# A change to a kernel

A Trainium2 kernel in raw Bass. Each change is traced through the code before it is run; then its result is given, and at the end why.

## The inputs

From the reference program:

~~~python
D_MODEL = 1024
BATCH = 1
SEQ = 256
DEPTH = 2
CTX_LEN = 256
GRID_W = 64
POOL_WIDTH = 512
POOL_WINDOWS = (2, 4, 8, 16)
POOL_GROUPS = len(POOL_WINDOWS)
POOL_GC = POOL_WIDTH // POOL_GROUPS
N_HEADS = 4
HEAD_DIM = 64
V_DIM = 2 * HEAD_DIM
QK_WIDTH = N_HEADS * 2 * HEAD_DIM
ATTN_WIDTH = N_HEADS * V_DIM
MIX_WIDTH = POOL_WIDTH + ATTN_WIDTH
IN_WIDTH = POOL_WIDTH + 2 * QK_WIDTH + ATTN_WIDTH
ROT_AXIS = HEAD_DIM // 2
ROPE_BASE = 10000.0
D_FF = 4 * D_MODEL
Q_BLOCK = 128
N_ADA = 6
EPS = 1e-6
N_EVEN = (DEPTH + 1) // 2
N_ODD = DEPTH // 2
A_HEADS = 8
A_HEAD_DIM = 64
A_WIDTH = A_HEADS * A_HEAD_DIM
MOBA_BLOCK = 256
MOBA_TOPK = 3
Q_CHUNK = 64
ROPE_THETA = 10000.0
B_HEADS = 8
B_HEAD_K = 32
B_HEAD_V = 64
B_KEY_WIDTH = B_HEADS * B_HEAD_K
B_VAL_WIDTH = B_HEADS * B_HEAD_V
GLA_GATE_RANK = 16
GLA_GATE_NORM = 16.0
GLA_CHUNK = 64
MIX_WIDTH_2 = A_WIDTH + B_VAL_WIDTH
EVEN_PROJ = 3 * A_WIDTH + 2 * B_KEY_WIDTH + B_VAL_WIDTH + GLA_GATE_RANK + B_VAL_WIDTH
def setup_inputs(seed=0):
    out = dict(first_inputs(seed))
    for name, value in second_inputs(seed + 1).items():
        if name != "x":
            out[name + "_2"] = value
    return out
def setup_inputs(seed=0):
    import zlib
    import numpy as np
    out = dict(_drawn_inputs(seed))
    spreads = {}
    factors = {'g_mix': 3.302,
     'lam_q2': 2.757,
     'lam_k2': 3.224,
     'g_subln': 4.524,
     'ffn_norm_g_2': 5.909,
     'final_norm_g_2': 22.885,
     'ev_gla_norm_g_2': 3.064,
     'od_b_a_2': 200.0,
     'od_b_x_2': 200.0,
     'od_w_in_2': 26.432,
     'od_conv_w_2': 27.096,
     'od_conv_b_2': 64.0,
     'od_w_a_2': 64.0,
     'od_w_x_2': 64.0,
     'od_lambda_2': 64.0,
     'od_w_out_2': 26.504,
     'ffn_conv_b_2': 3.389}
    for name, (base, spread) in spreads.items():
        noise = np.random.default_rng([zlib.crc32(name.encode()), seed]).standard_normal(out[name].shape)
        drawn = base * np.exp(spread * noise) if base else spread * noise
        out[name] = __import__('jax').numpy.asarray(drawn.astype(out[name].dtype))
    for name, factor in factors.items():
        out[name] = (out[name] * factor).astype(out[name].dtype)
    return out
~~~

## The kernel

This version passes the check below. Parts that the changes do not touch are left out, as marked.

~~~python
import concourse.bass as bass
from concourse import mybir
from contextlib import ExitStack
import math
import numpy as np
F32 = mybir.dt.float32
F32R = mybir.dt.float32r
I32 = mybir.dt.int32
ALU = mybir.AluOpType
ACT = mybir.ActivationFunctionType
AX_X = mybir.AxisListType.X
P = 128
D = 1024
KT = D // P
SEQ = 256
ALLT = 2 * SEQ
# ... lines 17 to 20 left out
N_WOUT = [8, 52]
# ... lines 22 to 60 left out
def build_program(nc, w_stream, w_ada, x_in, vec_in, cst_in, pool_mats, gla_masks, w_pool, w_gk, w_gk2,
                  out):
    ctx = ExitStack()
    with ctx:
        base = (nc.sbuf_base + 31) // 32 * 32
        top = [base]
        def place(name, shape, dt=F32, at=None):
            size = 4
            for d in shape[1:]:
                size *= d
            if at is None:
                at = top[0]
                top[0] += size
            return nc.alloc_sbuf_tensor_at(name, shape, dt, offset=at)
        x = place("x", [P, KT, ALLT])
        h_hi = place("h_hi", [P, KT, ALLT], F32R)
        h_lo = place("h_lo", [P, KT, ALLT], F32R)
        g_base = top[0]
        g_hi = place("g_hi", [P, KT, ALLT], F32R)
        g_lo = place("g_lo", [P, KT, ALLT], F32R)
# ... lines 81 to 85 left out
        acc2 = place("acc2", [P, 2, ALLT])
        a_base = top[0]
        sq = place("sq", [P, 2, 2, ALLT])
# ... lines 89 to 92 left out
        wp = place("wp", [P, 2, 4, P])
# ... lines 94 to 98 left out
        KB = 1024
        ada_r = [place(f"ada_r{i}", [P, KT * CH], at=r_base + 8 * i * KB) for i in range(4)]
        ada_g = [place(f"ada_g{i}", [P, KT * CH], at=g_base + 8 * i * KB) for i in range(4)]
        qT = place("qT", [P, 4, ALLT], at=r_base)
        kT = place("kT", [P, 4, ALLT], at=r_base + 8 * KB)
        v_tok = place("v_tok", [P, 4, 512], at=r_base + 16 * KB)
        u_tok = place("u_tok", [P, 4, 512], at=r_base + 24 * KB)
        h_raw = place("h_raw", [P, 2, ALLT], at=r_base + 18 * KB)
        relu = place("relu", [P, 2, 2, ALLT], at=r_base + 16 * KB)
        relu2 = place("relu2", [P, 2, ALLT], at=r_base + 24 * KB)
# ... lines 109 to 127 left out
        xr = place("xr", [P, KT, SEQ], at=r_base + 8 * KB)
        rg_r = place("rg_r", [P, KT, SEQ], at=r_base + 16 * KB)
        rg_i = place("rg_i", [P, KT, SEQ], at=r_base + 24 * KB)
        prob = place("prob", [P, 2, 2, 512], at=g_base)
        wgt = place("wgt", [P, 2, 512], at=g_base + 8 * KB)
        wgtT = place("wgtT", [P, 2, 512], at=g_base + 12 * KB)
        o_sq = place("o_sq", [P, 512], at=g_base + 16 * KB)
        o_n = place("o_n", [P, 2, 512], at=g_base + 18 * KB)
        o_raw = place("o_raw", [P, 4, 512], at=g_base + 24 * KB)
        rope_tmp = place("rope_tmp", [P, 2, SEQ], at=g_base + 20 * KB)
        pool_y = place("pool_y", [P, 2, SEQ], at=g_base + 22 * KB)
        pmat = place("pmat", [P, 2, 4, SEQ], at=g_base + 24 * KB)
        y_out = place("y_out", [P, KT, SEQ], at=g_base)
        a_p = place("a_p", [P, 2, 4, SEQ], at=g_base)
        a_pT = place("a_pT", [P, 2, 4, P], at=g_base + 8 * KB)
        a_o = place("a_o", [P, 2, SEQ], at=g_base + 12 * KB)
        attn = place("attn", [P, 4, 2, 2, P], at=g_base)
        attnX = place("attnX", [P, 4, 2, P], at=g_base + 8 * KB)
        dec = place("dec", [P, 2, 2, SEQ], at=g_base + 16 * KB)
        gq = place("gq", [P, 2, 2, SEQ], at=g_base + 24 * KB)
        gk = place("gk", [P, 2, 2, SEQ], at=g_base + 28 * KB)
        b_o = place("b_o", [P, 512], at=g_base + 20 * KB)
        b_sq = place("b_sq", [P, 512], at=g_base + 22 * KB)
        b_raw = place("b_raw", [P, 4, P], at=g_base + 12 * KB)
        gl_e = place("gl_e", [P, 2, SEQ], at=g_base + 12 * KB)
        gl_z = place("gl_z", [P, 2, SEQ], at=g_base + 14 * KB)
        gmask = place("gmask", [P, 8, P], I32, at=a_base)
        xr_hi = place("xr_hi", [P, KT, SEQ], F32R, at=g_base)
        xr_lo = place("xr_lo", [P, KT, SEQ], F32R, at=g_base + 8 * KB)
        rg_a = place("rg_a", [P, KT, SEQ], at=g_base + 16 * KB)
        rg_t = place("rg_t", [P, KT, SEQ], at=g_base + 24 * KB)
        ps = ctx.enter_context(nc.psum_tensor("ps", [P, 8, 512], F32))
# ... lines 160 to 170 left out
        pool_in, glam_in, gk_in = sem("pool_in"), sem("glam_in"), sem("gk_in")
# ... lines 172 to 177 left out
        py_done, py_copied, po_done, po_hi, po_lo = (
            sem("py_done"), sem("py_copied"), sem("po_done"), sem("po_hi"), sem("po_lo"))
        scores, nmax, exps, wgt_ready, wgtT_done, wgtT_copied, pv_done = (
            sem("scores"), sem("nmax"), sem("exps"), sem("wgt_ready"), sem("wgtT_done"), sem("wgtT_copied"),
# ... lines 182 to 208 left out
        def V(name, i=0, n=1):
            return vec[:, VEC[name] + i:VEC[name] + i + n]
        def C(name, n=256):
            return cst[:, CST[name]:CST[name] + n]
        ones, ident, causal = C("ones", P), C("ident", P), C("causal", P)
# ... lines 214 to 217 left out
        S_EPS, S_STD, S_RS, S_MAX, S_Z, S_R, S_NLAM, S_GS = 0, 1, 5, 9, 25, 33, 41, 43
        S_SQRT, S_LE, S_LAMP, S_OSS, S_OSTD, S_ORS = 45, 49, 53, 64, 80, 96
        def sm(c, n=1):
            return small[:, c:c + n]
        S2 = place("small2", [P, 64])
        assert top[0] <= nc.sbuf_usable_end, top[0]
        NORMS = [("mod", 0, 0, ALLT), ("mod", 0, 1, ALLT), ("mod", 1, 0, ALLT), ("mod", 1, 1, SEQ),
# ... lines 225 to 228 left out
        G0 = {"mlp0": 0, "mlp1": 32, "ffn0": 64, "od": 88, "ffn1": 96}
        X_AT = [0, 12, 44, 56, 88, 88, 104, 140, 154, 190]
        MOBA = {("S", 0): 0, ("S", 1): 3, ("S", 2): 6, ("S", 3): 9}
        for _u in range(4):
            MOBA["T", _u], MOBA["V", _u], MOBA["O", _u] = (MOBA["S", _u] + _d for _d in (2, 3, 4))
# ... lines 234 to 239 stand in the diff
        def _(sp):
            sp.dma_start(vec[:, :], vec_in).then_inc(vec_in_s, 16)
            for i in range(ADA_START):
                if i == 4:
                    sp.dma_start(x[:, :, :], x_in).then_inc(x_in_s, 16)
# ... lines 245 to 262 left out
        def _(pool):
            pool.memset(sm(S_EPS), EPS).then_inc(eps_set, 1)
            pool.memset(c_win[:, :, :], 0.0).then_inc(c_zero, 1)
            pool.dma_start(cst[:, :], cst_in).then_inc(cst_in_s, 16)
            for i in range(ADA_WIN):
                pool.wait_ge(ada_done, ADA_START + i - 1 if i >= 2 else 5 + i)
                pool.dma_start(ada_g[i % 2][:, :], w_ada[ADA_START + i]).then_inc(ada_win_in[i % 2], 16)
                if i == 1:
                    pool.wait_ge(ada_done, ADA_START)
                    pool.dma_start(wp[:, :, :, :], w_pool).then_inc(pool_in, 16)
                    pool.dma_start(pmat[:, :, :, :], pool_mats).then_inc(pool_in, 16)
# ... lines 274 to 279 left out
            pool.dma_start(pmat[:, :, :, :], pool_mats).then_inc(pool_in, 16)
# ... lines 281 to 286 left out
        def _(pe):
            mm = nc.tensor.matmul
# ... lines 289 to 294 left out
            def gemm_f(n, hi, lo, cols, ready, at=same, bank=None, free=None, middle=None):
                start_chunk(n, at, free)
                s = n % 2
                bank = 2 * s if bank is None else bank
                for k in range(KT):
                    if k == KT // 2:
                        pe.wait_ge(lo_ready, at(n + 1))
                        if middle is not None:
                            middle()
                    if ready is not None:
                        pe.wait_ge(ready[0], at_of(ready, at)(k + 1))
                    for m in range(2):
                        o = ps[:, bank + m, 0:cols.stop - cols.start]
                        wh, wl = w_hi[:, s, k, m * P:(m + 1) * P], w_lo[:, s, k, m * P:(m + 1) * P]
                        mm(o, wh, hi[:, k, cols], start=(k == 0), stop=False)
                        mm(o, wh, lo[:, k, cols], start=False, stop=False)
                        last = mm(o, wl, hi[:, k, cols], start=False, stop=(k == KT - 1))
                    if k == KT // 2 - 1:
                        last.then_inc(half_used, 1)
                last.then_inc(gemm_done, 1)
            def gemm_f_pair(n, hi, lo, cols, ready, at=same, free=(None, None), early=KT - 2,
                            middle=None):
                def part(n, ks):
                    s = n % 2
                    for k in ks:
                        if k == KT // 2:
                            pe.wait_ge(lo_ready, at(n + 1))
                        if ready is not None:
                            pe.wait_ge(ready[0], at_of(ready, at)(k + 1))
                        for m in range(2):
                            o = ps[:, 2 * s + m, 0:cols.stop - cols.start]
                            wh, wl = w_hi[:, s, k, m * P:(m + 1) * P], w_lo[:, s, k, m * P:(m + 1) * P]
                            mm(o, wh, hi[:, k, cols], start=(k == 0), stop=False)
                            mm(o, wh, lo[:, k, cols], start=False, stop=False)
                            last = mm(o, wl, hi[:, k, cols], start=False, stop=(k == KT - 1))
                        if k == KT // 2 - 1:
                            last.then_inc(half_used, 1)
                    return last
                for c in range(2):
                    start_chunk(n + c, at, free[c])
                    part(n + c, range(early))
                if middle is not None:
                    middle()
                for c in range(2):
                    part(n + c, range(early, KT)).then_inc(gemm_done, 1)
            def gemm_1(n, middle):
# ... lines 341 to 343 left out
                for m in range(2):
                    for k in range(KT):
                        o = ps[:, s, m * SEQ:(m + 1) * SEQ]
                        wh, wl = w_hi[:, s, k, m * P:(m + 1) * P], w_lo[:, s, k, m * P:(m + 1) * P]
                        mm(o, wh, h_hi[:, k, 0:SEQ], start=(k == 0), stop=False)
                        mm(o, wh, h_lo[:, k, 0:SEQ], start=False, stop=False)
                        last = mm(o, wl, h_hi[:, k, 0:SEQ], start=False, stop=(k == KT - 1))
                        if m and k == KT // 2 - 1:
                            last.then_inc(half_used, 1)
                    if m == 0:
                        middle()
# ... lines 355 to 359 left out
            def gemm_t(n, tiles, ready=None, bank=None, free=None, middle=None):
# ... lines 361 to 364 left out
                bank = 2 * s if bank is None else bank
                for i in range(tiles):
                    o = ps[:, bank + i // 2, (i % 2) * CH:(i % 2 + 1) * CH]
                    t = slice(i * P, (i + 1) * P)
                    for k in range(KT):
                        if i == 0 and k == KT // 2:
                            pe.wait_ge(lo_ready, n + 1)
                        mm(o, h_hi[:, k, t], w_hi[:, s, k, :], start=(k == 0), stop=False)
                        mm(o, h_lo[:, k, t], w_hi[:, s, k, :], start=False, stop=False)
                        last = mm(o, h_hi[:, k, t], w_lo[:, s, k, :], start=False, stop=(k == KT - 1))
                        if i == tiles - 1 and k == KT // 2 - 1:
                            last.then_inc(half_used, 1)
                    if i == 0 and middle is not None:
                        middle()
                last.then_inc(gemm_done, 1)
            def ada_chunk(i, group, weights, landed, count):
# ... lines 381 to 383 left out
                for k in range(KT):
                    j = k % 4
                    last = mm(ps[32 * j:32 * j + 32, 7, 0:CH], c_win[:, k, C_ZERO - 2 * i:C_ZERO - 2 * i + 32],
# ... lines 387 to 389 left out
            def ada_columns(group, n, it=None):
                pe.wait_ge(rows_ready, group + 1 if it is None else it + (group + 1))
                pe.wait_ge(ada_ready, group if it is None else it + group)
                for half in range(2):
                    last = mm(ps[:, 6, half * 2 * n:(half + 1) * 2 * n], rows[:, half * P:(half + 1) * P],
                              cst[:, CST["sel"]:CST["sel"] + 2 * n], start=True, stop=True)
                last.then_inc(col_done, 1)
            def norm_sums(k):
# ... lines 398 to 400 left out
                for j in range(nt):
                    for i, part in enumerate((acc2[:, 0], sq[:, 1, 0], sq[:, 1, 1])):
                        last = mm(ps[:, 4, j:j + 1], part[:, j * P:(j + 1) * P], ones[:, 0:1], start=(i == 0), stop=(i == 2))
                last.then_inc(ss_done, 1)
            def norm_broadcast(k):
                nt = NORMS[k][3] // P
                pe.wait_ge(diag_ready, k + 1)
                mm(ps[:, 5, 0:nt * P], ones, diag[:, 0:nt, :], start=True, stop=True).then_inc(rbc_ready, 1)
# ... lines 409 to 442 stand in the diff
                    u, kb = u0 + i, (ALLT - units[i][2]) // P
                    pe.wait_ge(wgt_ready, u + 1)
                    if i:
                        pe.wait_ge(wgtT_copied, u)
                    for b in range(kb):
                        last = nc.tensor.transpose(ps[:, 0, b * P:(b + 1) * P], wgt[:, u % 2, b * P:(b + 1) * P], ident)
                    last.then_inc(wgtT_done, 1)
                def values(i):
                    qt, hd, k0 = units[i]
                    u, kb = u0 + i, (ALLT - k0) // P
                    pe.wait_ge(wgtT_copied, u + 1)
                    if hd == 0 and i >= 4:
                        pe.wait_ge(o_copied, q0 + i // 4)
                    for b in range(kb):
                        last = mm(ps[:, 1, hd * P:(hd + 1) * P], wgtT[:, u % 2, b * P:(b + 1) * P],
                                  v_tok[:, k0 // P + b, hd * P:(hd + 1) * P], start=(b == 0), stop=(b == kb - 1))
                    last.then_inc(pv_done, 1)
# ... lines 460 to 475 stand in the diff
                        outputs(q0 + q)
                    pe.wait_ge(olo_ready, q0 + len(units) // 4)
                pe.wait_ge(o_copied, q0 + len(units) // 4)
                return finish
            pe.wait_ge(c_ready, 1)
            for n in range(ADA_START):
# ... lines 482 to 484 left out
                if n == 1:
                    pe.wait_ge(cst_in_s, 16)
                    pe.wait_ge(lam_prod, 1)
                    mm(ps[:, 0, 0:4], ones, small[:, S_LAMP:S_LAMP + 4], start=True, stop=True).then_inc(lam_sum, 1)
# ... lines 489 to 493 left out
            for l in range(2):
                n0 = N_WIN[l]
                hr = (h_ready, H0[f"win{l}"])
                for c in range(8):
                    n = n0 + c
                    if c < 4:
                        width = ALLT if l == 0 or c >= 2 else SEQ
                        gemm_f(n, h_hi, h_lo, slice(0, width), hr if c == 0 else None)
# ... lines 502 to 504 left out
                        if c in (2, 4, 6):
                            ada_columns(1 + c // 2, 4)
                        for m in range(2):
                            ada_chunk(2 * (c % 2) + m, 2 + c // 2, ada_g[m], ada_win_in[m], 16 * (c + 1))
                if l == 0:
# ... lines 510 to 528 stand in the diff
                    def ada_next(i):
                        if l == 0:
                            ada_chunk(i, it + 6, ada_r[i % 2], ada_mlp_in[i % 2], it * 48 + 16 * (i // 2 + 1))
                    for c in range(8):
                        n = N_MLP[l] + c
                        if c < 4:
                            gemm_f(n, h_hi, h_lo, width, (h_ready, H0[f"mlp{l}"]) if c == 0 else None, at)
                            ada_next(c)
                        elif c == 4:
                            gemm_f_pair(n, g_hi, g_lo, width, (g_ready, G0[f"mlp{l}"], 8, it), at)
                            ada_next(4)
                        elif c > 5:
                            gemm_f(n, g_hi, g_lo, width, None, at)
# ... lines 542 to 547 left out
            def moba(step, u):
                qt, hh, B = u // 2, u % 2, 2 + 3 * (u % 2)
                if step == "S":
# ... lines 551 to 555 left out
                    for j in range(4):
                        r = slice(64 * (j % 2), 64 * (j % 2) + 64)
                        last = mm(ps[:, B + j % 2, j // 2 * SEQ:j // 2 * SEQ + (qt + 1) * P],
                                  aq[r, 2 * hh + j // 2, qt * P:(qt + 1) * P], ak[r, 2 * hh + j // 2, 0:(qt + 1) * P],
                                  start=True, stop=True)
                    last.then_inc(m_scores, 1)
                elif step == "T":
                    pe.wait_ge(m_exp, u + 1)
                    for kb in range(qt + 1):
                        for j in range(4):
                            last = nc.tensor.transpose(ps[:, B + kb, j * P:(j + 1) * P], a_p[:, u % 2, j, kb * P:(kb + 1) * P],
                                                       ident)
                    last.then_inc(m_T, 1)
                elif step == "V":
                    pe.wait_ge(m_Tc, u + 1)
                    for j in range(4):
                        hd = 4 * hh + j
                        for kb in range(qt + 1):
                            last = mm(ps[:, B + 2, j * 64:(j + 1) * 64], a_pT[:, kb, j, :], av[:, kb, hd * 64:(hd + 1) * 64],
                                      start=(kb == 0), stop=(kb == qt))
                    last.then_inc(m_pv, 1)
                else:
                    pe.wait_ge(m_o, u + 1)
                    for i in range(2):
                        last = nc.tensor.transpose(ps[:, B + 2, SEQ + i * P:SEQ + (i + 1) * P], a_o[:, u % 2, i * P:(i + 1) * P],
                                                   ident)
# ... lines 582 to 585 left out
            for c in range(12):
                n = N_EV + c
                if c == 0:
                    gemm_f(n, h_hi, h_lo, slice(0, SEQ), (h_ready, H0["ev"]), bank=2)
                    pe.wait_ge(wgk_lo_ready, 1)
                    for k in range(KT):
                        mm(ps[0:16, 6, 0:SEQ], wgk_hi[:, k, :], h_hi[:, k, 0:SEQ], start=(k == 0), stop=False)
                        mm(ps[0:16, 6, 0:SEQ], wgk_hi[:, k, :], h_lo[:, k, 0:SEQ], start=False, stop=False)
# ... lines 594 to 659 left out
            for w in range(2):
# ... lines 661 to 667 left out
                for b in range(4):
                    for m in range(2):
                        o = ps[:, 4 * (1 - w) + b, m * SEQ:(m + 1) * SEQ]
                        for kk in range(2):
                            k = 2 * b + kk
                            wh, wl = w_hi[:, s, k, m * P:(m + 1) * P], w_lo[:, s, k, m * P:(m + 1) * P]
                            mm(o, wh, xr_hi[:, k, :], start=(kk == 0), stop=False)
                            mm(o, wh, xr_lo[:, k, :], start=False, stop=False)
                            last = mm(o, wl, xr_hi[:, k, :], start=False, stop=(kk == 1))
# ... lines 677 to 679 left out
            for n in N_GATE[1:]:
                if n == N_GATE[2]:
                    pe.wait_ge(sig_i, 2)
                gemm_f(n, h_hi, h_lo, slice(0, SEQ), None)
            gemm_f_pair(N_ODOUT, xr_hi, xr_lo, slice(0, SEQ), (rg_ylo, 0), early=KT // 2)
            for c in (2, 3):
                gemm_f(N_ODOUT + c, xr_hi, xr_lo, slice(0, SEQ), None)
# ... lines 687 to 690 left out
        def _(act):
# ... lines 692 to 695 left out
            def split_hi(n, at=same, it=None, per=0, parts=(0, 1)):
# ... lines 697 to 699 left out
                for part in parts:
# ... lines 701 to 704 left out
                    k = slice(part * KT // 2, (part + 1) * KT // 2)
                    A(w_hi[:, n % 2, k, :].rearrange("p k n -> p (k n)"), w_raw[:, n % 4, k.start * CH:k.stop * CH], ACT.Copy)\
# ... lines 707 to 715 left out
            def norm_root(k):
                w = NORMS[k][3]
                A(sm(S_SQRT), sm(S_EPS), ACT.Sqrt)
                act.wait_ge(ss_done, k + 1)
                A(small[:, S_STD:S_STD + w // P], ps[:, 4, 0:w // P], ACT.Sqrt, bias=sm(S_EPS), scale=1.0 / D)\
# ... lines 721 to 726 left out
            def norm_split(k):
                mode, p1, p2, w = NORMS[k]
                if H_NORM[k] is not None:
                    for t in range(KT):
                        n = KT * H_NORM[k] + t
                        act.wait_ge(norm_raw, n + 1)
                        if mode == "gain":
                            last = A(h_hi[:, t, 0:w], h_raw[:, t % 2, 0:w], ACT.Copy)
                        else:
                            for s in range(w // SEQ):
# ... lines 737 to 755 stand in the diff
                    act.wait_ge(nmax, u + 1)
# ... lines 757 to 763 stand in the diff
                    u, w = u0 + i, ALLT - units[i][2]
                    act.wait_ge(wgtT_done, u + 1)
                    A(wgtT[:, u % 2, 0:w], ps[:, 0, 0:w], ACT.Copy).then_inc(wgtT_copied, 1)
                def copy_o(q):
                    act.wait_ge(pv_done, u0 + 4 * (q - q0 + 1))
                    A(o_raw[:, q - q0, :], ps[:, 1, :], ACT.Copy).then_inc(o_copied, 1)
                def o_squares(q):
                    act.wait_ge(o_copied, q + 1)
                    if q > q0:
                        act.wait_ge(oss_ready, q)
                    A(o_sq[:, :], o_raw[:, q - q0, :], ACT.Square).then_inc(osq_ready, 1)
# ... lines 775 to 791 stand in the diff
                o_squares(q0 + nq - 1)
                A(sm(S_SQRT), sm(S_EPS), ACT.Sqrt)
                act.wait_ge(oss_ready, q0 + nq)
                A(small[:, S_OSTD:S_OSTD + 4 * nq], small[:, S_OSS:S_OSS + 4 * nq], ACT.Sqrt, bias=sm(S_EPS), scale=1.0 / P)\
                    .then_inc(ostd_ready, 1)
                for q in range(nq):
                    out_hi(q0 + q)
# ... lines 799 to 801 left out
            A(c_win[:, :, C_ZERO:C_ZERO + 2], V("c", 0, 16).rearrange("p (k s) -> p k s", s=2), ACT.Silu).then_inc(c_ready, 1)
            act.wait_ge(lam_sum, 1)
            A(sm(S_LE, 4), ps[:, 0, 0:4], ACT.Exp).then_inc(lam_exp, 1)
# ... lines 805 to 807 left out
            norm_root(0)
            split_hi(0)
            split_hi(1, parts=(0,))
            norm_split(0)
            split_hi(1, parts=(1,))
# ... lines 813 to 822 stand in the diff
                    if c < 3:
                        split_hi(n + 2, parts=(1,))
                    squares(2 * l + 1, c, n)
                norm(2 * l + 1, lambda: split_hi(N_MLP[l] + 1, parts=(1,)))
                w = ALLT if l == 0 else SEQ
# ... lines 828 to 858 left out
            def moba(step, u):
                qt, hh, B = u // 2, u % 2, 2 + 3 * (u % 2)
                if step == "S":
                    act.wait_ge(m_max, u + 1)
                    for j in range(4):
                        last = A(a_p[:, u % 2, j, 0:(qt + 1) * P], ps[:, B + j % 2, j // 2 * SEQ:j // 2 * SEQ + (qt + 1) * P],
                                 ACT.Exp, bias=sm(S_MAX + 4 * (u % 2) + 2 * (j % 2) + j // 2), scale=0.125,
                                 accum_out=sm(S_Z + 4 * (u % 2) + j))
                    last.then_inc(m_exp, 1)
                elif step == "T":
# ... lines 869 to 871 left out
                    A(a_pT[:, 0:qt + 1, :, :].rearrange("p k h t -> p k (h t)"), ps[:, B:B + qt + 1, :], ACT.Copy)\
                        .then_inc(m_Tc, 1)
                elif step == "O":
                    act.wait_ge(m_oT, u + 1)
                    t = slice(SEQ + qt * P, SEQ + (qt + 1) * P)
                    A(h_hi[:, 2 * hh:2 * hh + 2, t], ps[:, B + 2, SEQ:2 * SEQ].rearrange("p (i t) -> p i t", i=2), ACT.Copy)\
                        .then_inc(m_hi, 1)
            def decays(lv):
# ... lines 880 to 883 left out
                A(d, d, ACT.Exp, scale=-1.0 / 32).then_inc(l_dec, 1)
            act.wait_ge(gk_in, 32)
            A(wgk_hi[:, :, :], wgk[:, :, :], ACT.Copy).then_inc(wgk_hi_ready, 1)
            for c in range(12):
# ... lines 888 to 892 left out
                if c == 0:
                    act.wait_ge(gk_done, 1)
                    A(gkT[:, :], ps[0:16, 6, 0:SEQ], ACT.Copy).then_inc(gk_copied, 1)
                if c == 2:
# ... lines 897 to 899 left out
                    A(gl_e[:, :, :], gl_e[:, :, :], ACT.Exp, scale=-1.0).then_inc(e_ready, 1)
# ... lines 901 to 917 left out
            for t in range(2):
                act.wait_ge(b_rawr, t + 1)
                A(h_hi[:, 4:8, SEQ + t * P:SEQ + (t + 1) * P], b_raw[:, :, :], ACT.Copy).then_inc(b_hi, 1)
# ... lines 921 to 926 left out
            def ffn(l):
                def body(it, third):
# ... lines 929 to 933 left out
                    for c in range(12):
# ... lines 935 to 941 left out
                        if c < 8:
                            p = c % 2
                            act.wait_ge(gemm_done, at(n + 1))
                            for m in range(2):
                                o = 32 * p + 2 * (c // 2) + m
                                last = A(conv_y[:, p, m, :], ps[:, 2 * (n % 2) + m, 0:SEQ], ACT.Identity,
                                         scale=conv_w[:, o + 16:o + 17], bias=conv_w[:, o + 24:o + 25])
# ... lines 949 to 953 left out
                        if c < 8 and c % 2:
# ... lines 955 to 957 left out
                            A(g_hi[:, c - 1:c + 1, 0:SEQ], ffn_p[:, :, :], ACT.Copy).then_inc(prod_hi, 1)
# ... lines 959 to 963 left out
            A(S2[:, 0:8], V("lam_od", 0, 8), ACT.Abs).then_inc(lam_e, 1)
            act.wait_ge(lam_e, 1)
            A(S2[:, 0:8], S2[:, 0:8], ACT.Exp, scale=-1.0).then_inc(lam_e, 1)
            for c in range(4):
# ... lines 968 to 977 left out
                A(xr_hi[:, 2 * c:2 * c + 2, :], xr[:, 2 * c:2 * c + 2, :], ACT.Copy).then_inc(xc_hi, 1)
# ... lines 979 to 1005 left out
            def y_hi(i):
                act.wait_ge(rg_y, i + 1)
                A(xr_hi[:, RG_TILES[i], :], rg_r[:, RG_TILES[i], :], ACT.Copy).then_inc(rg_yhi, 1)
# ... lines 1009 to 1027 left out
        def _(dve):
            TT, TS, STT, CP = nc.vector.tensor_tensor, nc.vector.tensor_scalar, nc.vector.scalar_tensor_tensor, nc.vector.tensor_copy
# ... lines 1030 to 1052 left out
            def norm_diagonal(k):
# ... lines 1054 to 1057 left out
                TT(diag[:, 0:nt, :], bc(ident, nt), bcl(small[:, S_RS:S_RS + nt], P), ALU.mult).then_inc(diag_ready, 1)
# ... lines 1059 to 1063 left out
            def norm_apply(k):
                mode, p1, p2, w = NORMS[k]
                dve.wait_ge(rbc_ready, k + 1)
                if mode in ("x", "out"):
                    dst, done = (x, x_final) if mode == "x" else (y_out, out_ready)
                    for t in range(KT):
                        STT(dst[:, t, 0:w], x[:, t, 0:w], V(p1, t), ps[:, 5, 0:w], ALU.mult, ALU.mult).then_inc(done, 1)
                    return
                h0 = KT * H_NORM[k]
                def lo(t):
                    dve.wait_ge(norm_hi, h0 + t + 1)
                    if mode == "gain":
                        last = TT(h_lo[:, t, 0:w], h_raw[:, t % 2, 0:w], h_hi[:, t, 0:w].bitcast(F32), ALU.subtract)
                    else:
                        for s in range(w // SEQ):
                            c = slice(s * SEQ, (s + 1) * SEQ)
                            last = STT(h_lo[:, t, c], h_raw[:, t % 2, c], ada[:, p1, 24 * p2 + t, s:s + 1],
                                       h_hi[:, t, c].bitcast(F32), ALU.add, ALU.subtract)
                    last.then_inc(h_ready, 1)
                for t in range(KT):
                    if t >= 2:
                        dve.wait_ge(h_ready, h0 + t - 1)
                    if mode == "gain":
                        STT(h_raw[:, t % 2, 0:w], x[:, t, 0:w], V(p1, t), ps[:, 5, 0:w], ALU.mult, ALU.mult)\
                            .then_inc(norm_raw, 1)
                    else:
                        for s in range(w // SEQ):
                            c = slice(s * SEQ, (s + 1) * SEQ)
                            last = STT(h_raw[:, t % 2, c], x[:, t, c], mod[:, p1, p2, t, s:s + 1], ps[:, 5, c], ALU.mult,
# ... lines 1093 to 1111 left out
            def ada_mod(l, which):
                own.step(TS(mod[:, l, which, :, :], ada[:, l, 8 + 24 * which:16 + 24 * which, :], 1.0, None, ALU.add))
                own.join()
                return TT(mod[:, l, which, :, :], mod[:, l, which, :, :], bcl(V(("g_mix", "g_mlp")[which] + str(l), 0, 8), 2),
                          ALU.mult)
            def rope(dst, c, b, cos, sin, tmp, width, src=None):
# ... lines 1118 to 1120 left out
                for q in range(4):
                    f, t = slice(32 * q, 32 * q + 32), slice(32 * (q ^ 1), 32 * (q ^ 1) + 32)
                    last = TT(tmp[t, :, :], src[f], bc(sin[f, :], 2), ALU.mult)
                if width > SEQ:
                    last = CP(dst[:, 2 * c:2 * c + 2, SEQ:width], ps[:, b:b + 2, SEQ:width])
                return last
            def rope_add(dst, c, tmp, n):
# ... lines 1128 to 1146 stand in the diff
                def weights(i):
                    u, w = u0 + i, ALLT - units[i][2]
                    dve.wait_ge(exps, u + 1)
                    if u:
                        dve.wait_ge(wgt_ready, u)
                    own.step(nc.vector.reciprocal(small[:, S_R:S_R + 2], small[:, S_Z + 2 * (u % 2):S_Z + 2 * (u % 2) + 2]))
                    own.join()
                    own.step(TT(sm(S_R + 1), sm(S_R + 1), sm(S_NLAM + l), ALU.mult))
                    if i >= 2:
                        dve.wait_ge(wgtT_done, u - 1)
                    own.step(TS(wgt[:, u % 2, 0:w], prob[:, u % 2, 0, 0:w], sm(S_R), None, ALU.mult))
                    own.join()
                    STT(wgt[:, u % 2, 0:w], prob[:, u % 2, 1, 0:w], sm(S_R + 1), wgt[:, u % 2, 0:w], ALU.mult, ALU.add)\
                        .then_inc(wgt_ready, 1)
                def o_sums(q):
                    dve.wait_ge(osq_ready, q + 1)
                    c = S_OSS + 4 * (q - q0)
                    nc.vector.tensor_reduce(small[:, c:c + 4], o_sq[:, :].rearrange("p (h d) -> p h d", h=4), AX_X, ALU.add)\
                        .then_inc(oss_ready, 1)
                def normed(q):
                    if q - q0 >= 2:
                        dve.wait_ge(oT_done, q - 1)
                    c = S_ORS + 4 * (q - q0)
                    TT(o_n[:, q % 2, :].rearrange("p (h d) -> p h d", h=4), o_raw[:, q - q0, :].rearrange("p (h d) -> p h d", h=4),
                       bcl(small[:, c:c + 4], P), ALU.mult).then_inc(on_ready, 1)
                def out_lo(q):
# ... lines 1173 to 1190 stand in the diff
                own.join()
                normed(q0)
                for q in range(nq):
                    if q + 1 < nq:
                        normed(q0 + q + 1)
                    out_lo(q0 + q)
            def gated(n, tile0, l, part, at=same):
                dve.wait_ge(gemm_done, at(n + 1))
                for m in range(2):
                    for s in range(2 - l):
                        c = slice(s * SEQ, (s + 1) * SEQ)
                        t = tile0 + m
                        last = STT(x[:, t, c], ps[:, tile0 % 4 + m, c], ada[:, l, part + t, s:s + 1], x[:, t, c],
                                   ALU.mult, ALU.add)
                last.then_inc(psum_free, 1)
            def added(n, tile0, at=same):
                dve.wait_ge(gemm_done, at(n + 1))
                t = slice(tile0, tile0 + 2)
                TT(x[:, t, 0:SEQ], ps[:, 2 * (n % 2):2 * (n % 2) + 2, 0:SEQ], x[:, t, 0:SEQ], ALU.add).then_inc(psum_free, 1)
            dve.wait_ge(vec_in_s, 16)
            for l in range(2):
                last = TT(small[:, S_LAMP + 2 * l:S_LAMP + 2 * l + 2], V(f"lam{l}", 0, 2), V(f"lam{l}", 2, 2), ALU.mult)
            last.then_inc(lam_prod, 1)
            dve.wait_ge(lam_exp, 1)
            for l in range(2):
                own.step(TT(sm(S_NLAM + l), sm(S_LE + 2 * l + 1), sm(S_LE + 2 * l), ALU.subtract))
                own.step(TS(sm(S_GS + l), V(f"g_sub{l}"), 1.0 - LAM_INIT[l], None, ALU.mult))
                own.join()
                own.step(TS(sm(S_NLAM + l), sm(S_NLAM + l), -LAM_INIT[l], None, ALU.add))
# ... lines 1220 to 1234 left out
            for l in range(2):
                cos, sin = C("cos"), C("sin")
                for c in range(8):
# ... lines 1238 to 1241 left out
                    if c < 4:
                        dst = (qT, kT)[c // 2]
                        rope(dst, c % 2, b, cos, sin, rope_tmp, ALLT if l == 0 or c >= 2 else SEQ).then_inc(psum_free, 1)
                        rope_add(dst, c % 2, rope_tmp, n)
                    else:
                        dst = (v_tok, u_tok)[c // 2 - 2]
# ... lines 1248 to 1250 left out
                    split_lo(n + 2, parts=(1,))
                    if l == 0:
                        if c in (2, 4, 6):
                            ada_columns(0, 1 + c // 2, 4, 8 + 4 * c)
                        if c % 2:
# ... lines 1256 to 1265 stand in the diff
                    split_lo(n + 2, parts=(0,))
                    gated(n, 2 * c, l, 16)
                    if c < 3:
                        split_lo(n + 2, parts=(1,))
                    if c:
# ... lines 1271 to 1276 left out
                w = ALLT if l == 0 else SEQ
                per = 8
                def quarter(it, q):
                    def at(n):
                        return n + per * q if it is None else it * per + n
                    for c in range(8):
# ... lines 1283 to 1285 left out
                        if c < 4:
# ... lines 1287 to 1295 left out
                            TT(g_lo[:, 2 * c:2 * c + 2, 0:w], relu2[:, :, 0:w], g_hi[:, 2 * c:2 * c + 2, 0:w].bitcast(F32),
                               ALU.subtract).then_inc(g_ready, 2)
# ... lines 1298 to 1325 left out
            def moba(step, u):
                qt, hh, B, m4 = u // 2, u % 2, 2 + 3 * (u % 2), 4 * (u % 2)
                t = slice(SEQ + qt * P, SEQ + (qt + 1) * P)
# ... lines 1329 to 1347 left out
                elif step == "O":
                    dve.wait_ge(m_hi, u + 1)
                    TT(h_lo[:, 2 * hh:2 * hh + 2, t], ps[:, B + 2, SEQ:2 * SEQ].rearrange("p (i t) -> p i t", i=2),
                       h_hi[:, 2 * hh:2 * hh + 2, t].bitcast(F32), ALU.subtract).then_inc(m_lo, 1)
# ... lines 1352 to 1365 left out
            TT(wgk_lo[:, :, :], wgk[:, :, :], wgk_hi[:, :, :].bitcast(F32), ALU.subtract).then_inc(wgk_lo_ready, 1)
# ... lines 1367 to 1442 left out
            for t in range(2):
# ... lines 1444 to 1451 left out
                TT(h_lo[:, 4:8, c], b_raw[:, :, :], h_hi[:, 4:8, c].bitcast(F32), ALU.subtract).then_inc(b_lo, 1)
# ... lines 1453 to 1460 left out
            def ffn(l):
                def body(it, third):
# ... lines 1463 to 1471 left out
                    for c in range(12):
# ... lines 1473 to 1494 left out
                        if c < 8 and c % 2:
# ... lines 1496 to 1498 left out
                            TT(g_lo[:, c - 1:c + 1, 0:SEQ], ffn_p[:, :, :], g_hi[:, c - 1:c + 1, 0:SEQ].bitcast(F32),
                               ALU.subtract).then_inc(g_ready, 2)
# ... lines 1501 to 1525 left out
            for c in range(4):
# ... lines 1527 to 1543 left out
                TT(xr_lo[:, t, :], xr[:, t, :], xr_hi[:, t, :].bitcast(F32), ALU.subtract).then_inc(g_ready, 2)
# ... lines 1545 to 1551 left out
            def decay(half):
# ... lines 1553 to 1556 left out
                STT(rg_t[:, t, :], rg_r[:, t, :], 1.0, rg_t[:, t, :], ALU.add, ALU.mult).then_inc(rg_s, 1)
# ... lines 1558 to 1570 left out
            def y_lo(i):
                dve.wait_ge(rg_yhi, i + 1)
                t = RG_TILES[i]
                TT(xr_lo[:, t, :], rg_r[:, t, :], xr_hi[:, t, :].bitcast(F32), ALU.subtract).then_inc(rg_ylo, t.stop - t.start)
# ... lines 1575 to 1727 left out
~~~

## The check

Each version is built for the chip and then run in the instruction-level simulator with its race detector on. The run must end, and the outputs must be finite and agree with the reference within bounds. A version can fail by a data race, a semaphore race, a deadlock, NaN or inf, wrong values, a read of memory that it has not written, or a refusal by the build. The simulator fills memory that was never written with NaN and refuses most reads of bytes that still belong to an earlier tile.

## Change 1, to the kernel above

~~~diff
--- before.py
+++ after.py
@@ -234,6 +234,9 @@
         def moba_steps(c, end):
             slot = 2 * (c - 6) + 2 + end if c >= 6 else c - 4 if end else None
             return sorted((step for step, at in MOBA.items() if at == slot), key=lambda step: step[1])
+        UNITS = [[(qt, hd, 0 if qt < 2 else SEQ) for qt in range(4) for hd in range(4)],
+                 [(qt, hd, 0) for qt in range(2) for hd in range(4)]]
+        POOLS = [[(g, s) for g in range(4) for s in range(2)], [(g, 0) for g in range(4)]]
         RG_TILES = [slice(0, 4), slice(4, 6), slice(6, 8)]
         block = ctx.enter_context(nc.Block())
         @block.sync
@@ -409,34 +412,27 @@
             def norm(k):
                 norm_sums(k)
                 norm_broadcast(k)
-            def pooling(streams, m0, bank):
-                def mix_out(m, g):
-                    pe.wait_ge(py_copied, m + 1)
-                    if m - m0 >= 2:
-                        pe.wait_ge(po_lo, m - 1)
-                    mm(ps[:, bank + m % 2, 0:SEQ], wp[:, m0 // 8, g, :], pool_y[:, m % 2, :], start=True, stop=True)\
-                        .then_inc(po_done, 1)
-                todo = [(g, s) for g in range(4) for s in range(streams)]
-                for i, (g, s) in enumerate(todo):
-                    m = m0 + i
-                    if i >= 2:
-                        pe.wait_ge(py_copied, m - 1)
-                    for t in range(2):
-                        last = mm(ps[:, m % 2, 0:SEQ], u_tok[:, 2 * s + t, g * P:(g + 1) * P], pmat[:, t, g, :],
-                                  start=(t == 0), stop=(t == 1))
-                    last.then_inc(py_done, 1)
-                    if i:
-                        mix_out(m - 1, todo[i - 1][0])
-                mix_out(m0 + len(todo) - 1, todo[-1][0])
-            def attention(units, u0, q0, pool):
+            def pool_mean(m, g, s):
+                if m:
+                    pe.wait_ge(py_copied, m)
+                for t in range(2):
+                    last = mm(ps[:, 6, 0:SEQ], u_tok[:, 2 * s + t, g * P:(g + 1) * P], pmat[:, t, g, :],
+                              start=(t == 0), stop=(t == 1))
+                last.then_inc(py_done, 1)
+            def pool_mix(m, g, s):
+                pe.wait_ge(py_copied, m + 1)
+                if m:
+                    pe.wait_ge(po_lo, m)
+                mm(ps[:, 7, 0:SEQ], wp[:, m // 8, g, :], pool_y[:, m % 2, :], start=True, stop=True).then_inc(po_done, 1)
+            def attention(units, u0, q0, pools, m0):
                 def score(i):
                     qt, hd, k0 = units[i]
                     u = u0 + i
-                    if i >= 3:
-                        pe.wait_ge(exps, u - 2)
+                    if i >= 2:
+                        pe.wait_ge(exps, u - 1)
                     for a in range(2):
                         r = slice(64 * a, 64 * a + 64)
-                        last = mm(ps[:, 2 + 2 * (u % 3) + a, 0:ALLT - k0], qT[r, hd, qt * P:(qt + 1) * P],
+                        last = mm(ps[:, 2 + 2 * (u % 2) + a, 0:ALLT - k0], qT[r, hd, qt * P:(qt + 1) * P],
                                   kT[r, hd, k0:ALLT], start=True, stop=True)
                     last.then_inc(scores, 1)
                 def transposes(i):
@@ -460,16 +456,19 @@
                 def outputs(q):
                     pe.wait_ge(on_ready, q + 1)
                     for hd in range(4):
-                        last = nc.tensor.transpose(ps[:, 2 + q - q0, hd * P:(hd + 1) * P], o_n[:, q % 2, hd * P:(hd + 1) * P], ident)
+                        last = nc.tensor.transpose(ps[:, 4 + q - q0, hd * P:(hd + 1) * P], o_n[:, q % 2, hd * P:(hd + 1) * P], ident)
                     last.then_inc(oT_done, 1)
                 score(0)
                 score(1)
-                pool()
-                score(2)
                 for i in range(len(units)):
+                    m = m0 + i // 2
+                    if i % 2 == 0:
+                        pool_mean(m, *pools[i // 2])
+                    if i + 2 < len(units):
+                        score(i + 2)
                     transposes(i)
-                    if i + 3 < len(units):
-                        score(i + 3)
+                    if i % 2:
+                        pool_mix(m, *pools[i // 2])
                     values(i)
                 def finish():
                     for q in range(len(units) // 4):
@@ -510,19 +509,13 @@
                     ada_columns(5, 4)
                 pe.wait_ge(psum_free, n0 + 8)
                 pe.wait_ge(ada_ready, 6 + 4 * l)
-                def pool():
-                    pe.wait_ge(pool_in, 32 + 16 * l)
-                    pooling(2 - l, 8 * l, (6, 2)[l])
-                    pe.wait_ge(po_lo, 8 + 4 * l)
-                if l == 0:
-                    finish = attention([(qt, hd, 0 if qt < 2 else SEQ) for qt in range(4) for hd in range(4)], 0, 0, pool)
-                else:
-                    finish = attention([(qt, hd, 0) for qt in range(2) for hd in range(4)], 16, 4, pool)
-                for c in range(4):
-                    n = N_WOUT[l] + c
-                    gemm_f(n, h_hi, h_lo, slice(0, ALLT if l == 0 else SEQ), None, middle=finish if c == 0 else None)
+                pe.wait_ge(pool_in, 32 + 16 * l)
+                finish = attention(UNITS[l], 16 * l, 4 * l, POOLS[l], 8 * l)
+                width = slice(0, ALLT if l == 0 else SEQ)
+                gemm_f_pair(N_WOUT[l], h_hi, h_lo, width, None, early=KT // 2, middle=finish)
+                for c in (2, 3):
+                    gemm_f(N_WOUT[l] + c, h_hi, h_lo, width, None)
                 norm(2 * l + 1)
-                width = slice(0, ALLT if l == 0 else SEQ)
                 with pe.Fori(0, 4) as it:
                     def at(n):
                         return it * 8 + n
@@ -737,19 +730,12 @@
                                 c = slice(s * SEQ, (s + 1) * SEQ)
                                 last = A(h_hi[:, t, c], h_raw[:, t % 2, c], ACT.Identity, bias=ada[:, p1, 24 * p2 + t, s:s + 1])
                         last.then_inc(norm_hi, 1)
-            def pooling(streams, m0, l):
-                todo = [(g, s) for g in range(4) for s in range(streams)]
-                def scaled(m, g, s):
-                    act.wait_ge(po_done, m + 1)
-                    A(h_hi[:, g, s * SEQ:(s + 1) * SEQ], ps[:, (6, 2)[l] + m % 2, 0:SEQ], ACT.Copy, scale=V(f"s_pool{l}", g))\
-                        .then_inc(po_hi, 1)
-                for i, (g, s) in enumerate(todo):
-                    m = m0 + i
-                    act.wait_ge(py_done, m + 1)
-                    A(pool_y[:, m % 2, :], ps[:, m % 2, 0:SEQ], ACT.Copy).then_inc(py_copied, 1)
-                    if i:
-                        scaled(m - 1, *todo[i - 1])
-                scaled(m0 + len(todo) - 1, *todo[-1])
+            def pool_mean(m):
+                act.wait_ge(py_done, m + 1)
+                A(pool_y[:, m % 2, :], ps[:, 6, 0:SEQ], ACT.Copy).then_inc(py_copied, 1)
+            def pool_scaled(m, l, g, s):
+                act.wait_ge(po_done, m + 1)
+                A(h_hi[:, g, s * SEQ:(s + 1) * SEQ], ps[:, 7, 0:SEQ], ACT.Copy, scale=V(f"s_pool{l}", g)).then_inc(po_hi, 1)
             def attention(units, u0, q0, l):
                 def exponentials(i):
                     u, w = u0 + i, ALLT - units[i][2]
@@ -757,7 +743,7 @@
                     if i >= 2:
                         act.wait_ge(wgt_ready, u - 1)
                     for a in range(2):
-                        last = A(prob[:, u % 2, a, 0:w], ps[:, 2 + 2 * (u % 3) + a, 0:w], ACT.Exp,
+                        last = A(prob[:, u % 2, a, 0:w], ps[:, 2 + 2 * (u % 2) + a, 0:w], ACT.Exp,
                                  bias=sm(S_MAX + 2 * (u % 4) + a), scale=0.125, accum_out=sm(S_Z + 2 * (u % 2) + a))
                     last.then_inc(exps, 1)
                 def copyT(i):
@@ -775,17 +761,21 @@
                 def out_hi(q):
                     act.wait_ge(oT_done, q + 1)
                     qt = units[4 * (q - q0)][0]
-                    A(h_hi[:, 4:8, qt * P:(qt + 1) * P], ps[:, 2 + q - q0, :].rearrange("p (h t) -> p h t", h=4), ACT.Copy,
+                    A(h_hi[:, 4:8, qt * P:(qt + 1) * P], ps[:, 4 + q - q0, :].rearrange("p (h t) -> p h t", h=4), ACT.Copy,
                       scale=small[:, S_GS + l:S_GS + l + 1]).then_inc(ohi_ready, 1)
                 nq = len(units) // 4
                 exponentials(0)
-                pooling(2 - l, 8 * l, l)
                 for i in range(len(units)):
+                    m = 8 * l + i // 2
+                    if i % 2 == 0:
+                        pool_mean(m)
                     if i + 1 < len(units):
                         exponentials(i + 1)
                     if i >= 4 and i % 4 == 0:
                         copy_o(q0 + i // 4 - 1)
                     copyT(i)
+                    if i % 2:
+                        pool_scaled(m, l, *POOLS[l][i // 2])
                     if i >= 4 and i % 4 == 0:
                         o_squares(q0 + i // 4 - 1)
                 copy_o(q0 + nq - 1)
@@ -813,10 +803,7 @@
             for l in range(2):
                 for n in range(N_WIN[l], N_WIN[l] + 8):
                     split_hi(n + 2)
-                if l == 0:
-                    attention([(qt, hd, 0 if qt < 2 else SEQ) for qt in range(4) for hd in range(4)], 0, 0, l)
-                else:
-                    attention([(qt, hd, 0) for qt in range(2) for hd in range(4)], 16, 4, l)
+                attention(UNITS[l], 16 * l, 4 * l, l)
                 for c in range(4):
                     n = N_WOUT[l] + c
                     split_hi(n + 2, parts=(0,))
@@ -1128,19 +1115,16 @@
                 dve.wait_ge(psum_free, n + 1)
                 d = dst[:, 2 * c:2 * c + 2, 0:SEQ]
                 own.step(TT(d, d, tmp[:, :, :], ALU.add))
-            def pooling(streams, m0, l):
-                todo = [(g, s) for g in range(4) for s in range(streams)]
-                for i, (g, s) in enumerate(todo):
-                    m = m0 + i
-                    dve.wait_ge(po_hi, m + 1)
-                    c = slice(s * SEQ, (s + 1) * SEQ)
-                    STT(h_lo[:, g, c], ps[:, (6, 2)[l] + m % 2, 0:SEQ], V(f"s_pool{l}", g), h_hi[:, g, c].bitcast(F32),
-                        ALU.mult, ALU.subtract).then_inc(po_lo, 1)
+            def pool_lo(m, l, g, s):
+                dve.wait_ge(po_hi, m + 1)
+                c = slice(s * SEQ, (s + 1) * SEQ)
+                STT(h_lo[:, g, c], ps[:, 7, 0:SEQ], V(f"s_pool{l}", g), h_hi[:, g, c].bitcast(F32), ALU.mult, ALU.subtract)\
+                    .then_inc(po_lo, 1)
             def attention(units, u0, q0, l):
                 def maxima(i):
                     u, k0 = u0 + i, units[i][2]
                     dve.wait_ge(scores, u + 1)
-                    b, c = 2 + 2 * (u % 3), S_MAX + 2 * (u % 4)
+                    b, c = 2 + 2 * (u % 2), S_MAX + 2 * (u % 4)
                     own.step(nc.vector.tensor_reduce(small[:, c:c + 2], ps[:, b:b + 2, 0:ALLT - k0], AX_X, ALU.max))
                     own.join()
                     TS(small[:, c:c + 2], small[:, c:c + 2], -0.125, None, ALU.mult).then_inc(nmax, 1)
@@ -1173,18 +1157,20 @@
                     dve.wait_ge(ohi_ready, q + 1)
                     qt = units[4 * (q - q0)][0]
                     t = slice(qt * P, (qt + 1) * P)
-                    STT(h_lo[:, 4:8, t], ps[:, 2 + q - q0, :].rearrange("p (h t) -> p h t", h=4), sm(S_GS + l),
+                    STT(h_lo[:, 4:8, t], ps[:, 4 + q - q0, :].rearrange("p (h t) -> p h t", h=4), sm(S_GS + l),
                         h_hi[:, 4:8, t].bitcast(F32), ALU.mult, ALU.subtract).then_inc(olo_ready, 1)
                 nq = len(units) // 4
                 maxima(0)
                 maxima(1)
-                pooling(2 - l, 8 * l, l)
                 for i in range(len(units)):
                     weights(i)
                     if i + 2 < len(units):
                         maxima(i + 2)
+                    if i and i % 2 == 0:
+                        pool_lo(8 * l + i // 2 - 1, l, *POOLS[l][i // 2 - 1])
                     if i >= 4 and i % 4 == 1:
                         o_sums(q0 + i // 4 - 1)
+                pool_lo(8 * l + len(units) // 2 - 1, l, *POOLS[l][-1])
                 o_sums(q0 + nq - 1)
                 dve.wait_ge(ostd_ready, l + 1)
                 own.step(nc.vector.reciprocal(small[:, S_ORS:S_ORS + 4 * nq], small[:, S_OSTD:S_OSTD + 4 * nq]))
@@ -1256,10 +1242,7 @@
                             ada_rows(ADA_START + 2 * (c + 1))
                 if l == 0:
                     ada_columns(0, 5, 4, 40)
-                if l == 0:
-                    attention([(qt, hd, 0 if qt < 2 else SEQ) for qt in range(4) for hd in range(4)], 0, 0, l)
-                else:
-                    attention([(qt, hd, 0) for qt in range(2) for hd in range(4)], 16, 4, l)
+                attention(UNITS[l], 16 * l, 4 * l, l)
                 dve.wait_ge(ada_ready, 6 + 4 * l)
                 for c in range(4):
                     n = N_WOUT[l] + c
~~~

### Trace

1. The diff in order.
 - UNITS and POOLS tables: 16 and 8 units, 8 and 4 pool items.
 - PE `pooling` becomes `pool_mean` (bank 6) and `pool_mix` (bank 7), semaphores py_copied, py_done, po_lo, po_done. Score banks go from `u % 3` to `u % 2` (2 to 5).
 - PE outputs move to banks `4 + q - q0`; pool steps are interleaved with units.
 - The `pool()` closure goes, and with it `pe.wait_ge(po_lo, 8 + 4 * l)`. W_out chunks 0 and 1 become `gemm_f_pair(..., early=KT // 2, middle=finish)`.
 - ACT: `pool_mean`, `pool_scaled`, exp banks, outputs in banks 4+.
 - DVE: `pool_lo`, `maxima` banks, `out_lo` banks, calls.

2. Tables. For l=0, `UNITS[0]` has 16 entries and `POOLS[0][i // 2]` reaches 7; for l=1, 8 entries and index 3. `16 * l`, `4 * l`, `8 * l` give the old u0, q0 and m0. `wp[:, m // 8]` is 0 for m 0..7 and 1 for 8..11. All indices fit.

3. Score banks. Unit u uses banks 2+2(u%2) and the next. Does score(2) overwrite unit 0? It waits exps >= 1; exponentials(0) itself waits nmax 1, so both readers are done. score(15) waits exps >= 14, that is unit 13, same parity. Across layers score(0) of l=1 follows the psum_free wait for the win chunks. This closes.

4. Banks 6 and 7. The first pool_mean of l=0 follows `ada_columns(5, 4)` and `pe.wait_ge(ada_ready, 6)`. pool_mean(m) waits py_copied m, so ACT has emptied bank 6. pool_mix(m) waits po_lo m, so DVE has finished bank 7, and DVE follows po_hi. The outputs in banks 6 and 7 wait on_ready, which DVE issues after its final pool_lo. No bank conflict appears there.

5. Could the interleave deadlock? Trip i=0: PE runs pool_mean(0), then score(2) on exps 1, then transposes(0) on wgt_ready 1. ACT runs exp(0), pool_mean(0), exp(1), copyT(0). Trip i=1: score(3) waits exps 2, transposes(1) waits wgt_ready 2, pool_mix(0) waits py_copied 1. ACT runs exp(2), copyT(1), pool_scaled(0). DVE at i=2: weights(2) needs exps 3 (given), maxima(4) needs scores 5, from score(4), which waits exps 3; then pool_lo(0) needs po_hi 1 (given). pool_mix(1) at i=3 needs po_lo 1. At i=15 pool_mix(7) needs po_lo 7, from DVE at i=14. No cycle.

6. What do the interleaved pool items share with attention memory? `o_raw = place("o_raw", [P, 4, 512], at=g_base + 24 * KB)` and `pmat = place("pmat", [P, 2, 4, SEQ], at=g_base + 24 * KB)` are the same 8 KB. Formerly every mean was finished before the first copy_o. Now ACT at i=4 runs copy_o(0), which fills g_base+24K to 26K, namely pmat[:, 0, 0:2, :]. Item m=3 is (1, 1), and PE runs it at i=6 reading pmat[:, 0, 1, :].

7. Is that overwrite ordered? ACT at i=4 waits py_done 3 before copy_o(0), so earlier reads are over. PE in values(4) waits o_copied 1, before pool_mean(3). The order is fixed: m=3 reads attention output as pooling weights. copy_o(1) at i=8 fills 26K to 28K, pmat[:, 0, 2:4, :]; m=5 (2, 1) at i=10, m=6 and m=7 then read it. Those pool values are wrong on every schedule, without being a race. In l=1, copy_o(4) touches only groups 0 and 1 at t=0, while the remaining item 11 is group 3, so that layer is spared.

8. The other pool scratch: pool_y sits at 22K to 24K, o_n at 18K to 22K, o_sq at 16K to 18K, wgtT at 12K to 16K. These stay disjoint. pool_y[m%2] is rewritten at m+2 only after PE has issued pool_mean(m+2), behind pool_mix(m) on its in-order queue.

9. The removed wait. `pe.wait_ge(po_lo, 8 + 4 * l)` guarded W_out's k=0..3 operands. Which wait stands before the pair now? PE's last pool wait is pool_mix(7): po_lo >= 7. Then values(15) waits wgtT_copied 16, and attention ends with `pe.wait_ge(o_copied, q0 + 4)`. The pair has ready None, and its part over range(4) precedes `middle()`; finish, with its on_ready and olo_ready waits, comes after.

10. h_hi: ACT issues pool_scaled(7) at i=15 before copy_o(3). ACT is strict FIFO by the Trainium skill's "PSUM — Partial Sum Buffer" page, so o_copied 4 also stands behind po_hi 8. That operand closes.

11. h_lo: DVE issues pool_lo(7) after its loop, writing `h_lo[:, 3, 256:512]` for (g=3, s=1) and incrementing po_lo to 8. The early part at k=3 reads `lo[:, 3, 0:512]` through `mm(o, wh, lo[:, k, cols], ...)`. Does anything PE has observed come after that DVE write? wgt_ready 16 precedes it in DVE order; o_copied depends on PE's pv_done and ACT, and ACT has seen DVE only up to nmax and wgt_ready 16, with oss_ready at most 3, which precede it too. lo_ready is waited at k=4, outside the early part, and chunks 8 and 9 had their weights split around the win phase. The body of start_chunk is left out; its printed arguments carry nothing about po_lo. So the read and the write are unordered.

12. Layer 1 repeats it: pool_mix(11) waits po_lo 11, pool_lo(11) writes h_lo[:, 3, 0:256], and the early part at chunk 52 reads it with po_lo 12 never waited.

13. Pair banks: chunks 8 and 9 use 0..3, outputs use 4..7. Banks 0 and 1 are emptied before o_copied 4; 2 and 3 held scores whose exps are complete. `gated` reads banks tile0 % 4, matching.

14. Ranking: the h_lo read at W_out's k=3 has no ordering with pool_lo of the last item, and the race detector would meet it during the run. The pmat overwrite makes finite wrong numbers, noticed only at the final comparison. A data race is forecast first, with wrong values behind it.

Verdict before the run: it fails with a data race (chance of passing: 3 in 100).

### Result

The version read memory that it had not written, or went out of bounds.

~~~text
RuntimeError: Attempt to read data for sbuf tensor pmat_113 (id: 70) accessed memory that's potentially conflicting with
  - o_raw_110 (line 74, 
~~~

## Trying a fix

Steps 6 and 7 found it: pmat_113 is read after o_raw_110 overwrote shared bytes; the message is cut at line 74. Attention needs separate storage: sq's 8 KB, idle between norms, fits o_raw. Steps 11 and 12 also require the removed po_lo wait before each W_out pair.

~~~diff
--- before.py
+++ after.py
@@ -134,5 +134,5 @@
         o_sq = place("o_sq", [P, 512], at=g_base + 16 * KB)
         o_n = place("o_n", [P, 2, 512], at=g_base + 18 * KB)
-        o_raw = place("o_raw", [P, 4, 512], at=g_base + 24 * KB)
+        o_raw = place("o_raw", [P, 4, 512], at=a_base)
         rope_tmp = place("rope_tmp", [P, 2, SEQ], at=g_base + 20 * KB)
         pool_y = place("pool_y", [P, 2, SEQ], at=g_base + 22 * KB)
@@ -512,4 +512,5 @@
                 pe.wait_ge(pool_in, 32 + 16 * l)
                 finish = attention(UNITS[l], 16 * l, 4 * l, POOLS[l], 8 * l)
+                pe.wait_ge(po_lo, 8 + 4 * l)
                 width = slice(0, ALLT if l == 0 else SEQ)
                 gemm_f_pair(N_WOUT[l], h_hi, h_lo, width, None, early=KT // 2, middle=finish)
~~~

Both o_raw and sq hold 2048 floats per partition, so no space is added. The last out_hi and out_lo follow every normed read before sq is rewritten. The po_lo counts 8 and 12 need only pool items already issued by PE, so the wait can finish. The main risk is a left-out tensor or DMA using a_base during attention; that is unlikely because sq must survive each norm. Chance of passing: 84 in 100.

The patched version passed the check.

The patched version passed in the simulator, and it was not run on a chip. The move cures the fault: `pmat` and `o_raw` no longer share bytes, and the interleaving stays. That `sq` is idle during attention rests partly on left-out lines. The printed `gmask` also stands at `a_base`, and the DMA that fills it is left out, so its timing cannot be read here. The pass does not prove the `po_lo` wait needed, since no run tested it alone. It gives up only the overlap of the pair's early part with the last `pool_lo`.

## Why change 1 failed

The check's own rule decides: the simulator refuses most reads of bytes that another tensor has taken over, even where waits order the write before the read. Before the change, `pool()` ended with `pe.wait_ge(po_lo, 8 + 4 * l)` ahead of the unit loop. A chip would be harmed too (not run): by the code's own order, PE would use attention output as pooling weights in layer 0.

The trace in hindsight. Steps 6 and 7 reached the real cause and its first item. The wrong pool values of step 7 are what a chip would compute. Step 14 was false for this check: it said the overwrite "makes finite wrong numbers, noticed only at the final comparison". It did not test this against the check's sentence that the simulator "refuses most reads of bytes that still belong to an earlier tile".

Step 14 also ranked the `h_lo` race first, although `pool_mean` at i=6 comes well before W_out, which follows the unit loop.

The missing order for `h_lo` in steps 11 and 12 is a second fault by the printed code; the body of `start_chunk` is left out, and no run showed the fault. The patched version does not have it: `pe.wait_ge(po_lo, 8 + 4 * l)` stands before the pair.

To carry over. When a change interleaves two phases that used to run one after the other, list the buffers of each that share an address and find the first read of bytes that the other phase has written and that have not been rewritten for the reader since. Under this check most reads after such an ordered overwrite are refused, before any comparison of outputs.
